# A change to a kernel

A Trainium2 kernel in Tile. Each change is traced through the code before it is run; then its result is given, and at the end why.

## The inputs

From the reference program:

~~~python
D_MODEL = 1024
BATCH = 1
SEQ = 256
DEPTH = 1
CHUNK = 64
EPS = 1e-6
GLA_HEADS = 4
GLA_DK = 128
GLA_DV = 128
GLA_LOWRANK = 16
GLA_TAU = 16.0
GLA_QK = GLA_HEADS * GLA_DK
GLA_V = GLA_HEADS * GLA_DV
SGU_GROUPS = 4
SGU_GROUP_DIM = 128
SGU_BLOCK = 128
SGU_W = SGU_GROUPS * SGU_GROUP_DIM
PEER_HEADS = 8
PEER_DKEY = 256
PEER_NKEYS = 128
PEER_TOPK = 16
PEER_EXPERTS = PEER_NKEYS * PEER_NKEYS
PEER_TOKEN_BLOCK = 128
IN_COLS = (GLA_QK, GLA_QK, GLA_V, GLA_V, GLA_LOWRANK, SGU_W, SGU_W, D_MODEL, D_MODEL)
IN_WIDTH = sum(IN_COLS)
GRID_W = 64
CTX_LEN = 256
RET_HEADS = 4
RET_DK = 256
RET_DV = 512
RET_CHUNK = 128
FOURIER_GROUPS = 4
FOURIER_DG = 256
D_FF = 2816
ROPE_BASE = 10000.0
N_MOD = 9
RET_QK = RET_HEADS * RET_DK
RET_V = RET_HEADS * RET_DV
FOURIER_W = FOURIER_GROUPS * FOURIER_DG
IN_COLS_2 = 2 * RET_QK + 2 * RET_V + FOURIER_W + 2 * D_MODEL
_drawn_inputs = setup_inputs
def setup_inputs(seed=0):
    out = dict(first_inputs(seed))
    for name, value in second_inputs(seed + 1).items():
        if name != "x":
            out[name + "_2"] = value
    return out
def setup_inputs(seed=0):
    import zlib
    import numpy as np
    out = dict(_drawn_inputs(seed))
    spreads = {}
    factors = {'gla_norm_g': 3.865,
     'sgu_ln_g': 6.014,
     'sgu_ln_b': 6.093,
     'sgu_b': 3.85,
     'final_g': 2.771,
     'c_ctx_2': 3.789,
     'b_ada_2': 3.154,
     'norm_ffn1_2': 8.0,
     'norm_mix_2': 8.0,
     'ret_gn_w_2': 25.823,
     'norm_ffn2_2': 31.095,
     'norm_final_2': 8.103}
    for name, (base, spread) in spreads.items():
        noise = np.random.default_rng([zlib.crc32(name.encode()), seed]).standard_normal(out[name].shape)
        drawn = base * np.exp(spread * noise) if base else spread * noise
        out[name] = __import__('jax').numpy.asarray(drawn.astype(out[name].dtype))
    for name, factor in factors.items():
        out[name] = (out[name] * factor).astype(out[name].dtype)
    return out
~~~

## The kernel

This version passes the check below. Parts that the changes do not touch are left out, as marked.

~~~python
from contextlib import ExitStack
import numpy as np
import concourse.bacc as _bacc
import concourse.bass as bass
import concourse.tile as _tile
from concourse import mybir
from concourse._compat import with_exitstack
from concourse.bass_utils import run_bass_kernel_spmd as _run
F32 = mybir.dt.float32
F32R = mybir.dt.float32r
F16 = mybir.dt.float16
U16 = mybir.dt.uint16
# ... lines 13 to 16 left out
P = 128
T = 256
D = 1024
KD = D // P
EPS = 1e-6
NEG = -3.0e38
NFF = 22
GSCALE = 16384.0
RAW = 3
# ... lines 26 to 38 left out
class Emit:
    def __init__(self, nc, raw, split, ahead_raw, ahead_split):
        self.nc, self.raw, self.split = nc, raw, split
# ... lines 42 to 44 left out
    def later(self, fn, n=0):
        self.late.append([n, fn])
# ... lines 47 to 53 left out
    def run(self, items, begin=None):
# ... lines 55 to 62 left out
                raws[nd] = self.raw.tile([P, 1024], F32, name="raw", tag="raw")
# ... lines 64 to 79 left out
        for kind, ap, fn in items:
# ... lines 81 to 108 left out
    out, k, acc = [], 0, 0.0
# ... lines 110 to 123 left out
def spread_by(a, b):
    total = sum(c for c, _ in b)
    out, j, done = [], 0, 0.0
# ... lines 127 to 145 left out
def body(ctx, tc, I, out):
    nc = tc.nc
    act, dve, pe, pool = nc.scalar, nc.vector, nc.tensor, nc.gpsimd
    const = ctx.enter_context(tc.tile_pool(name="const", bufs=1))
    rawp = ctx.enter_context(tc.tile_pool(name="rawp", bufs=RAW))
    splp = ctx.enter_context(tc.tile_pool(name="splp", bufs=3))
    npool = ctx.enter_context(tc.tile_pool(name="npool", bufs=1))
    psA = ctx.enter_context(tc.tile_pool(name="psA", bufs=4, space=PSUM))
    psB = ctx.enter_context(tc.tile_pool(name="psB", bufs=4, space=PSUM))
    ctx.enter_context(tc.manual_schedule())
    em = Emit(nc, rawp, splp, RAW, 3)
    def bankA():
        return psA.tile([P, 512], F32, name="acc", tag="acc")
    def bankB():
        return psB.tile([P, 512], F32, name="wk", tag="wk")
# ... lines 161 to 164 left out
    act.activation(out=dummy, in_=one, func=AF.Sqrt)
    def table(func):
        act.activation(out=dummy, in_=one, func=func)
    vec = const.tile([P, NVEC], F32, name="vec")
    modx = const.tile([P, 72], F32, name="modx")
    modc = const.tile([P, 40], F32, name="modc")
    def V(name):
        w = dict(VEC)[name]
        return vec[:, VOFF[name]:VOFF[name] + w]
    Sx = ExitStack()
    state = Sx.enter_context(tc.tile_pool(name="state", bufs=1))
# ... lines 176 to 180 left out
    ORDER = [1, 0, 3, 2, 5, 4, 7, 6]
    def mm3(o, whi, wlo, xhi, xlo, start, stop):
        pe.matmul(o, whi, xhi, start=start, stop=False)
        pe.matmul(o, whi, xlo, start=False, stop=False)
        pe.matmul(o, wlo, xhi, start=False, stop=stop)
    NSCR = {"pa": 6, "pb": 3, "pd": 4}
    def scr(wk, shape=(P, 512)):
        return wk.tile(list(shape), F32, name="scr", tag="scr", bufs=NSCR[wk.name])
    def norm_sq(x, wk):
        def squares():
            for j in range(4):
# ... lines 192 to 204 stand in the diff
        r2 = scr(wk)[:, :width]
        dve.reciprocal(out=r2, in_=r)
        return r2
    def apply_norm(x, r, gain, hi, lo, wk, shift=None, ks=range(KD)):
        late = []
        def low(k, n):
            if shift is None:
                dve.tensor_tensor(out=lo[:, k, :], in0=n, in1=hi[:, k, :], op=ALU.subtract)
            else:
                dve.scalar_tensor_tensor(out=lo[:, k, :], in0=n, scalar=shift[:, k:k + 1], in1=hi[:, k, :],
                                         op0=ALU.add, op1=ALU.subtract)
        for k in ks:
            n = wk.tile([P, T], F32, name="nn", tag="nn", bufs=2 if wk.name == "pb" else 3)
            dve.scalar_tensor_tensor(out=n, in0=x[:, k, :], scalar=gain[:, k:k + 1], in1=r,
                                     op0=ALU.mult, op1=ALU.mult)
            if shift is None:
                act.copy(hi[:, k, :], n)
            else:
                act.activation(out=hi[:, k, :], in_=n, func=AF.Identity, bias=shift[:, k:k + 1])
            late.append((k, n))
            if len(late) > 1:
                low(*late.pop(0))
        low(*late.pop(0))
    def parts(x, gain, y, wk, pairs=range(4), ready=None, qs=None):
        qs = [] if qs is None else qs
        late = []
        def low(d):
            dve.scalar_tensor_tensor(out=y[1][:, d, 0:T], in0=x[:, d, :], scalar=gain[:, d:d + 1], in1=y[0][:, d, 0:T],
                                     op0=ALU.mult, op1=ALU.subtract)
        for p in pairs:
            for d in (2 * p + 1, 2 * p):
                if ready is not None:
                    ready(d)
                act.activation(out=y[0][:, d, 0:T], in_=x[:, d, :], func=AF.Identity, scale=gain[:, d:d + 1])
                late.append(d)
                if len(late) > 1:
                    low(late.pop(0))
            qs.append(scr(wk))
            act.activation(out=qs[-1], in_=x[:, 2 * p:2 * p + 2, :].rearrange("p a t -> p (a t)"), func=AF.Square)
        low(late.pop(0))
        return qs
    def shift_parts(c0, y):
        sh = modx[:, c0:c0 + 8].unsqueeze(2).to_broadcast([P, KD, 2])
        act.copy(y[0][:, :, T:T + 2], sh)
        dve.tensor_tensor(out=y[1][:, :, T:T + 2], in0=sh, in1=y[0][:, :, T:T + 2], op=ALU.subtract)
    def root(ps, wk, scale=1.0 / D, bias=None):
        r = npool.tile([P, T], F32, name="rr", tag="rr", bufs=1)
        act.activation(out=r, in_=ps[:, :T], func=AF.Sqrt, bias=(eps if bias is None else bias)[:, 0:1], scale=scale)
        return r
    def before(aps, y, keep, key, bank, width=T + 2):
        def fn(sp):
            ps = [bank() for _ in sp]
            yh, yl = y()
            for k in ORDER:
                sl = slice(k * P, k * P + P)
                for (hi, lo), p in zip(sp, ps):
                    mm3(p[:, :width], hi[:, sl], lo[:, sl], yh[:, k, :width], yl[:, k, :width], k == ORDER[0],
                        k == ORDER[-1])
# ... lines 263 to 278 stand in the diff
        act.copy(hi, src)
        dve.tensor_tensor(out=lo, in0=src, in1=hi, op=ALU.subtract)
    def split_half(src, hi, lo):
        act.activation(out=hi, in_=src, func=AF.Copy, scale=0.5)
        dve.scalar_tensor_tensor(out=lo, in0=src, scalar=0.5, in1=hi, op0=ALU.mult, op1=ALU.subtract)
    def fm(ap, x, evac, bank=bankB):
        def fn(hi, lo):
            ps = bank()
            xh, xl = x()
            for k in range(KD):
                sl = slice(k * P, k * P + P)
                mm3(ps[:, :T], hi[:, sl], lo[:, sl], xh[:, k, :], xl[:, k, :], k == 0, k == KD - 1)
            em.later(lambda: evac(ps))
        return ("w", ap, fn)
    def fm2(aps, x, evacs, bank=bankB):
        def fn(sp):
            ps = [bank() for _ in sp]
            xh, xl = x()
            for k in range(KD):
                sl = slice(k * P, k * P + P)
                for (hi, lo), p in zip(sp, ps):
                    mm3(p[:, :T], hi[:, sl], lo[:, sl], xh[:, k, :], xl[:, k, :], k == 0, k == KD - 1)
            for p, e in zip(ps, evacs):
                em.later(lambda p=p, e=e: e(p))
        return ("w", list(aps), fn)
    def tm(aps, xs, evac, bank):
        box = {}
        items = []
        for u in range(4):
            def fn(hi, lo, u=u):
                if u == 0:
                    box["ps"] = [[bank() for _ in range(2)] for _ in xs]
                for kk in range(2):
                    k = 2 * u + kk
                    sl = slice(kk * 512, kk * 512 + 512)
                    for i, x in enumerate(xs):
                        xh, xl = x()
                        for t in range(2):
                            ts = slice(t * P, t * P + P)
                            o = box["ps"][i][t]
                            pe.matmul(o, xh[:, k, ts], hi[:, sl], start=k == 0, stop=False)
                            pe.matmul(o, xh[:, k, ts], lo[:, sl], start=False, stop=False)
                            pe.matmul(o, xl[:, k, ts], hi[:, sl], start=False, stop=k == KD - 1)
                if u == 3:
                    for i in range(len(xs)):
                        for t in range(2):
                            em.later(lambda i=i, t=t: evac(i, t, box["ps"][i][t]))
            items.append(("w", aps[u], fn))
        return items
    class Acc:
        def __init__(self):
            self.b = None
        def step(self, hi, lo, xh, xl, first, last):
            if first:
                self.b = [bankA() for _ in range(4)]
            for d in range(KD):
                sl = slice(d * P, d * P + P)
                o = self.b[d // 2][:, (d % 2) * T:(d % 2) * T + T]
# ... lines 337 to 378 stand in the diff
                mh, ml = hold.pop(("m", j))
                acc.step(hi, lo, mh, ml, j == 0, j == NFF - 1)
# ... lines 381 to 423 stand in the diff
    hT = {}
    S = {}
    A = ExitStack()
    pa = A.enter_context(tc.tile_pool(name="pa", bufs=1))
    hst = A.enter_context(tc.tile_pool(name="hst0", bufs=1))
    x0 = hst.tile([P, KD, T], F32, name="x0")
# ... lines 430 to 434 left out
    ones = const.tile([P, P], F32, name="ones")
    dve.memset(ones, 1.0)
    eps = const.tile([P, 1], F32, name="eps")
    dve.memset(eps, EPS)
    eps2 = const.tile([P, 1], F32, name="eps2")
    dve.memset(eps2, EPS * EPS)
# ... lines 441 to 470 left out
    for n in ("k1", "k2"):
        kT.append(state.tile([P, P], F32, name=n))
# ... lines 473 to 483 left out
        dve.reciprocal(out=S["r"], in_=S["r"])
# ... lines 485 to 500 left out
    sga = pa.tile([P, KD, T], F32, name="sga")
# ... lines 502 to 509 left out
        def f(i, t, ps):
            act.copy(dst[:, t, :], ps)
# ... lines 512 to 518 left out
    def ev_act(dst, func, scale=1.0):
        def f(j):
            def g(ps):
                act.activation(out=dst[:, j, :], in_=ps[:, :T], func=func, scale=scale)
            return g
# ... lines 524 to 547 left out
        def f():
            ps = bankB()
            pe.matmul(ps, maskL, la[:, t, :], start=True, stop=True)
            def g():
                e = scr(pa)
                act.activation(out=e, in_=ps, func=AF.Exp)
                dve.tensor_tensor(out=ktm[:, t, :], in0=e, in1=ktm[:, t, :], op=ALU.mult)
            em.later(g)
        return ("e", None, f)
    def gla_dec():
        ps = bankB()
# ... lines 559 to 609 left out
        def f():
            r = S["gr", p][:, a * T:a * T + T]
            dve.reciprocal(out=r, in_=r)
        return ("e", None, f)
    def gla_y(p):
        def f():
            o, r = S["go", p][0], S["gr", p]
            dve.tensor_tensor(out=o.rearrange("p a t -> p (a t)"), in0=o.rearrange("p a t -> p (a t)"), in1=r,
                              op=ALU.mult)
            for hh in range(2):
                h = 2 * p + hh
                dve.scalar_tensor_tensor(out=o[:, hh, :], in0=o[:, hh, :], scalar=V("gla_norm_g")[:, h:h + 1],
                                         in1=silr[:, h, :], op0=ALU.mult, op1=ALU.mult)
            split(o, ya[0][:, 2 * p:2 * p + 2, :], ya[1][:, 2 * p:2 * p + 2, :])
# ... lines 624 to 637 left out
        def f():
            mv, sd = S["mv", t], S["sd", t]
            dve.reciprocal(out=sd[:, 1:2], in_=sd[:, 0:1])
            n = scr(pa)
            dve.scalar_tensor_tensor(out=mv[:, 1:2], in0=mv[:, 0:1], scalar=-1.0, in1=sd[:, 1:2],
                                     op0=ALU.mult, op1=ALU.mult)
            act.activation(out=n, in_=gsv[:, t, :], func=AF.Identity, scale=sd[:, 1:2], bias=mv[:, 1:2])
            dve.tensor_tensor(out=n, in0=n, in1=rows["sgu_ln_g"], op=ALU.mult)
            dve.tensor_tensor(out=vn[:, t, :], in0=n, in1=rows["sgu_ln_b"], op=ALU.add)
        return ("e", None, f)
    def sgu_mix(p):
        def f():
            ps = bankB()
            for gg in range(2):
                g = 2 * p + gg
                for b in range(2):
                    c0 = gg * T + b * P
# ... lines 655 to 692 left out
    def branch(u, y, is_b):
        def fn(hi, lo):
            ps = bankB()
            for jj in range(2):
                for k in range(4):
                    sl = slice((jj * 4 + k) * P, (jj * 4 + k) * P + P)
# ... lines 699 to 719 left out
    def wout(k):
        def fn(hi, lo):
            accw.step(hi, lo, mh[:, k, :], ml[:, k, :], k == 0, k == KD - 1)
            if k == 1:
                table(AF.Sqrt)
            if k == KD - 1:
                wdone()
        return fn
    def wdone():
        def add(d):
# ... lines 730 to 734 left out
        dve.reciprocal(out=S["r"], in_=S["r"])
# ... lines 736 to 739 left out
    def ada(j, who):
        def fn(raw):
            for w in who:
                dst = modx if w == 0 else modc
                dve.tensor_tensor_reduce(out=raw, in0=raw, in1=CS[w], scale=1.0,
                                         scalar=V("b_ada_2")[:, j:j + 1], op0=ALU.mult, op1=ALU.add,
                                         accum_out=dst[:, j:j + 1])
        return ("r", I["ada"][j], fn)
    em.rows(pa, 2, 32)
    items = merge(main, [ada(j, (1,)) for j in range(32)], first=4, every=0.66)
# ... lines 750 to 758 left out
    def open_b():
        A.close()
        g0 = Gx.enter_context(tc.tile_pool(name="g0", bufs=1))
        B["G", 0] = g0.tile([P, 64, T], F32, name="G0")
        pb = Bx.enter_context(tc.tile_pool(name="pb", bufs=1))
# ... lines 764 to 775 left out
    def ctx_norm(name, c0):
# ... lines 777 to 789 left out
        def c(k0, k1):
            apply_norm(B["ctx"], st["r"], st["g"], B["n"][0], B["n"][1], B["p"], shift=modc[:, c0:c0 + 8],
                       ks=range(k0, k1))
        return [a, b, lambda: c(0, 3), lambda: c(3, 6), lambda: c(6, 8)]
    def ev_qc(j):
        def f(ps):
            q = B["p"].tile([P, T], F32, name="qc", tag="qc", bufs=3)
            act.copy(q, ps[:, :T])
            B["qc", j] = q
        return f
    def score(j):
        def f():
            q = B.pop(("qc", j))
            ps = bankB()
            for t in range(2):
                pe.matmul(ps[:, t * P:t * P + P], q[:, t * P:t * P + P], kT[j % 2], start=True, stop=True)
            def g():
                for t in range(2):
                    act.copy(B["s", j % 2, t][:, j // 2, :], ps[:, t * P:t * P + P])
            em.later(g)
# ... lines 810 to 823 left out
        def f():
            top16([(B["s", s_, t][:, h, :], B["v", s_, t][:, h, :], B["i", s_, t][:, h, :]) for s_ in range(2)], P)
# ... lines 826 to 828 left out
        def f():
            c = B["p"].tile([P, 8, 64], F32, name="cand", tag="cand", bufs=1)
            for a0, na, nb, c0 in SEG:
                dve.tensor_tensor(
                    out=c[:, :, c0:c0 + na * nb].rearrange("p h (a b) -> p h a b", a=na),
                    in0=B["v", 0, t][:, :, a0:a0 + na].unsqueeze(3).to_broadcast([P, 8, na, nb]),
                    in1=B["v", 1, t][:, :, 0:nb].unsqueeze(2).to_broadcast([P, 8, na, nb]), op=ALU.add)
            B["cand"] = c
        return ("e", None, f)
    def topc(t, h):
        def f():
            top16([(B["cand"][:, g, :], B["vals", t][:, g, :], B["ci", t][:, g, :]) for g in (h, h + 1)], 64)
        return ("e", None, f)
    def pick(t, s_):
        def a():
# ... lines 844 to 846 left out
            key = pb.tile([P, 8, 16], F16, name="pkey", tag="pkey", bufs=1)
            dve.tensor_copy(key, B["i", s_, t])
            if s_ == 0:
# ... lines 850 to 853 left out
                key = st
# ... lines 855 to 864 left out
        def b():
            pos, key = B["eq"]
# ... lines 867 to 871 left out
        def c():
            eq, key = B["eq"]
            eq4 = eq.rearrange("p (h k) a -> p h k a", h=8)
            dve.tensor_tensor(out=eq4, in0=eq4, in1=key.unsqueeze(2).to_broadcast([P, 8, 16, 16]), op=ALU.mult)
        def d():
            eq, key = B["eq"]
# ... lines 878 to 915 left out
    NG = 8
# ... lines 917 to 978 left out
        def f(ps):
            t = B["p"].tile([P, T], F32, name="qc", tag="qc", bufs=3)
            act.copy(t, ps[:, :T])
            act.dma_start(out=kD[:, c, :], in_=t)
        return f
    def ev_vc(h):
        def f(i, t, ps):
            v = scr(B["p"])
            center(ps, v, B["p"])
            pool.dma_start(out=vD[:, t, h, :], in_=v)
# ... lines 989 to 1056 left out
    def open_rows():
        Cgx.close()
        em.rows(Cx.enter_context(tc.tile_pool(name="prow", bufs=1)), 2, 112)
    accp = Acc()
    def expert_u(b):
        def fn(hi, lo):
            pc = C["p"]
            ps = bankB()
            xh, xl = hT["n2"]
            for k in range(KD):
                sl = slice(k * P, k * P + P)
# ... lines 1068 to 1074 left out
        return fn
    def ready(b, a):
        ah, al = apair()
        split(a, ah, al)
# ... lines 1079 to 1082 left out
        def f():
            a = C["e"][:, b - 64, :]
            dve.tensor_tensor(out=a, in0=a, in1=B["G", 1][:, b - 64, :], op=ALU.mult)
            ready(b, a)
        return ("e", None, f)
    def expert_v(b):
        def fn(hi, lo):
            ah, al = C.pop(("a", b))
            accp.step(hi, lo, ah, al, b == 0, b == P - 1)
            if b == P - 1:
                done_c()
        return fn
    E_ = {}
    Ex = ExitStack()
    def open_pd():
        Cx.close()
        Gx.close()
        Sx.close()
        pd = Ex.enter_context(tc.tile_pool(name="pd", bufs=1))
        E_["p"] = pd
        E_["x"] = pd.tile([P, KD, T], F32, name="x")
        h1 = pd.tile([P, KD, T], F32, name="h1")
# ... lines 1105 to 1120 stand in the diff
        return y[:, 0], y[:, 1]
    def done_c():
        pd, x, h1, fg = E_["p"], E_["x"], E_["h1"], V("final_g")
        def add(d):
# ... lines 1125 to 1154 stand in the diff
        return ("w", I["pv"][b], expert_v(b))
    oh, pl = zip(*[gbuild(1, g) for g in range(T // NG)])
    first = []
    after = {1: 0, 61: 31}
    after.update({2 * g: g for g in range(1, 31)})
    for b in range(64):
# ... lines 1161 to 1163 left out
        if b in after:
            g = after[b]
            first += [oh[g]] + ([pl[g - 1]] if g else [])
        if b == 62:
            first += [pl[31]]
# ... lines 1169 to 1175 left out
    last = [("e", None, open_pd), ev(P - 2), ("e", None, lambda: table(AF.Sqrt)), ev(P - 1)]
    adas = [ada(j, (0,)) for j in range(72)]
    items += [("e", None, open_c)] + first + spread(second[:-3], adas) + second[-3:] + last
    def gain_of(pl, name, c0):
        g = pl.tile([P, KD], F32, name="gain", tag="gain", bufs=3)
        dve.scalar_tensor_tensor(out=g, in0=modx[:, c0:c0 + 8], scalar=1.0, in1=V(name), op0=ALU.add, op1=ALU.mult)
        return g
    def half_gate(c0, factor):
        hg = E_["p"].tile([P, KD], F32, name="hg", tag="hg", bufs=2)
        dve.tensor_scalar(out=hg, in0=modx[:, c0:c0 + 8], scalar1=factor, scalar2=None, op0=ALU.mult)
        return hg
    def add_to_x(acc, hg):
        x = E_["x"]
        def add(d):
            dve.scalar_tensor_tensor(out=x[:, d, :], in0=acc.o(d), scalar=hg[:, d:d + 1], in1=x[:, d, :],
                                     op0=ALU.mult, op1=ALU.add)
        return add
    def x_parts(acc, name, c0, g0, factor, y):
        hg = half_gate(g0, factor)
        E_["g"] = gain_of(E_["p"], name, c0 + 8)
# ... lines 1196 to 1207 stand in the diff
    Mx, Kx, Ax = ExitStack(), ExitStack(), ExitStack()
    def open_d():
        pm = Mx.enter_context(tc.tile_pool(name="pm", bufs=1))
        M["p"] = pm
        M["sga"] = pm.tile([P, KD, T], F32, name="sga2")
        M["sgf"] = pm.tile([P, KD, T], F32, name="sgf2")
        M["f"] = pm.tile([P, 2, D], F32, name="ftm")
        M["y"] = [(pm.tile([P, 4, T], F32R, name=f"yh{n}"), pm.tile([P, 4, T], F32R, name=f"yl{n}")) for n in range(2)]
        pk = Kx.enter_context(tc.tile_pool(name="pk", bufs=1))
# ... lines 1217 to 1220 left out
        M["D"] = pk.tile([P, 4, 2, 384], F32, name="D")
# ... lines 1222 to 1224 left out
        pool.dma_start(out=M["dr"], in_=I["decay"].partition_broadcast(P))
        pool.dma_start(out=M["kc"], in_=kD)
        pool.dma_start(out=M["vc"], in_=vD)
        E_["fx"] = ExitStack()
        E_["fp"] = E_["fx"].enter_context(tc.tile_pool(name="pf", bufs=1))
    def f1_done(acc):
# ... lines 1231 to 1246 stand in the diff
        dve.tensor_scalar(out=m, in0=z, scalar1=0.0, scalar2=None, op0=ALU.min)
        a = pk.tile([P, 8], F32, name="da")
        dve.scalar_tensor_tensor(out=a, in0=m, scalar=2.0, in1=z, op0=ALU.mult, op1=ALU.subtract)
        act.activation(out=a, in_=a, func=AF.Exp)
        act.activation(out=a, in_=a, func=AF.Ln, bias=one[:, 0:1])
        lg = pk.tile([P, 8], F32, name="lg")
        dve.tensor_tensor(out=lg, in0=m, in1=a, op=ALU.subtract)
        M["lg"] = lg
    def decay_dist(s_):
        def f():
            pf = E_["fp"]
            w = pf.tile([P, 2, 384], F32, name="dw", tag="dw", bufs=1)
# ... lines 1259 to 1275 left out
    def decay(s_, h):
        def f():
            e = E_["fp"].tile([P, 2, 384], F32, name="dx", tag="dx", bufs=1)
            lg, w = M["lg"], M["dw"]
            for n in range(2):
                act.activation(out=e[:, n, :], in_=w[:, n, :], func=AF.Exp, scale=lg[:, n * 4 + h:n * 4 + h + 1])
            if s_ == 0:
                dve.tensor_tensor(out=e, in0=e, in1=M["dk"], op=ALU.mult)
                dve.tensor_tensor(out=M["D"][:, h, 0, :], in0=e[:, 0, :], in1=e[:, 1, :], op=ALU.add)
            else:
                dve.tensor_tensor(out=e[:, 0, :], in0=e[:, 0, :], in1=e[:, 1, :], op=ALU.add)
                dve.tensor_scalar(out=M["D"][:, h, 1, :], in0=e[:, 0, :], scalar1=1.0 / 16.0, scalar2=None, op0=ALU.mult)
        return ("e", None, f)
    def qk(h, which):
        def rot(ps):
            M["ps"] = ps
        def rot2(ps1):
            ps = [M["ps"], ps1]
            dst = M["kx"] if which else M["qx"]
            pd, rope = E_["p"], M["rope"]
            t = [scr(pd, (P, 2, T)) for _ in range(2)]
            for i in range(2):
                dve.tensor_tensor(out=t[i], in0=ps[i][:, :T].unsqueeze(1).to_broadcast([P, 2, T]), in1=rope,
                                  op=ALU.mult)
# ... lines 1300 to 1307 stand in the diff
            if h == t == 0:
                M["vx"] = M["k"].tile([P, 2, 4, 512], F32, name="vx", tag="vx", bufs=1)
            center(ps, M["vx"][:, t, h, :], E_["p"])
        return f
    def gunit(h, j):
        def ev(ps):
            act.activation(out=E_["h1"][:, 4 * (h % 2) + j, :], in_=ps[:, :T], func=AF.Silu)
            if j == 3:
                table(AF.Sqrt)
        return fm(I["wg"][4 * h + j], XN, ev)
    def att_s(h):
        def f():
            sc = M["r"].tile([P, 4, T], F32, name="sc", tag="sc", bufs=1)
            for p in range(2):
                ps = bankB()
# ... lines 1323 to 1328 left out
                for t in (1, 0):
                    m0 = P * (1 - t)
                    dve.tensor_tensor(out=sc[:, 2 * p + t, :], in0=ps[:, t * T:t * T + T],
                                      in1=M["D"][:, h, p, m0:m0 + T], op=ALU.mult)
            M["sc", h] = sc
        return ("e", None, f)
    def att_o(h):
        def f():
            sc = M.pop(("sc", h))
            pd = E_["p"]
# ... lines 1339 to 1363 left out
    def att_n(h):
        def f():
            ns, s = M.pop(("o", h))
            pd = E_["p"]
            p2 = bankB()
            pe.matmul(p2[:, :T], ones, s[:, :T], start=True, stop=False)
            pe.matmul(p2[:, :T], ones, s[:, T:], start=False, stop=True)
            r = rstd_of(p2, 512, T, pd)
            yh, yl = M["y"][h % 2]
            for p in range(2):
                n = ns[p]
                dve.tensor_tensor(out=n, in0=n, in1=r.unsqueeze(1).to_broadcast([P, 2, T]), op=ALU.mult)
                split(n, yh[:, 2 * p:2 * p + 2, :], yl[:, 2 * p:2 * p + 2, :])
        return ("e", None, f)
    accr = Acc()
    def pret(h, c):
        def fn(hi, lo):
            yh, yl = M["y"][h % 2]
            k = 4 * h + c
            accr.step(hi, lo, yh[:, c, :], yl[:, c, :], k == 0, k == 15)
            if k == 15:
                for d in ORDER:
                    dve.scalar_tensor_tensor(out=M["sga"][:, d, :], in0=M["sga"][:, d, :], scalar=1.0,
                                             in1=accr.o(d), op0=ALU.add, op1=ALU.mult)
        return fn
    def ev_f(g):
# ... lines 1390 to 1399 stand in the diff
        po = Kx.enter_context(tc.tile_pool(name="po", bufs=1))
        M["po"] = po
        M["csl"] = po.tile([P, 2, 512], F32, name="csl")
        M["cd"] = po.tile([P, 2, 2, T], F32, name="cd")
        pool.dma_start(out=M["csl"], in_=I["tab"][:, 512:1536].rearrange("p (a t) -> p a t", a=2))
        pool.dma_start(out=M["cd"], in_=I["tab"][:, 1536:2560].rearrange("p (s a t) -> p s a t", s=2, a=2))
        M["fo"] = npair(po, "fo")
        M["m"] = npair(po, "m")
    def four1(g, a):
        def f():
            ps = bankB()
            c = 2 * g + a
            for t in range(2):
                pe.matmul(ps, M["f"][:, t, c * P:c * P + P], M["csl"][:, t, :], start=t == 0, stop=t == 1)
            q = M["po"].tile([P, 512], F32, name="pq", tag="pq", bufs=4)
            act.copy(q, ps)
            M["pq", c] = q
        return ("e", None, f)
    def four2(g):
        def f():
            ps = bankB()
# ... lines 1421 to 1427 left out
            q = scr(E_["p"], (P, 2, T))
            act.copy(q.rearrange("p a t -> p (a t)"), ps)
            split(q, M["fo"][0][:, 2 * g:2 * g + 2, :], M["fo"][1][:, 2 * g:2 * g + 2, :])
        return ("e", None, f)
    def ev_four(j):
        def f(ps):
            t = scr(E_["p"])[:, :T]
            dve.scalar_tensor_tensor(out=t, in0=M["sgf"][:, j, :], scalar=1.0, in1=ps[:, :T],
                                     op0=ALU.add, op1=ALU.mult)
            dve.tensor_tensor(out=t, in0=t, in1=M["sga"][:, j, :], op=ALU.add)
            em.later(lambda: split_half(t, M["m"][0][:, j, :], M["m"][1][:, j, :]))
        return f
    accm = Acc()
    def mixout(k):
        def fn(hi, lo):
            accm.step(hi, lo, M["m"][0][:, k, :], M["m"][1][:, k, :], k == 0, k == KD - 1)
# ... lines 1444 to 1450 stand in the diff
        Mx.close()
        E_["fp"] = E_["fx"].enter_context(tc.tile_pool(name="pf2", bufs=1))
    def f2_done(acc):
        add = add_to_x(acc, half_gate(64, 0.5))
        for d in ORDER:
            add(d)
        x, pd = E_["x"], E_["p"]
        r = rstd_of(norm_sq(x, pd), D, T, pd)
        for d in range(KD):
            o = pd.tile([P, T], F32, name="nn", tag="nn", bufs=3)
# ... lines 1461 to 1473 stand in the diff
        items += tm(I["wv"][4 * h:4 * h + 4], [XN], ev_v(h), bankA)
    for h in range(4):
# ... lines 1476 to 1483 stand in the diff
    items += [att_o(0)] + gu[1][:1] + [att_s(1), att_n(0)] + gu[1][1:] + [att_o(1)] + pr[0]
    items += [att_s(2), att_n(1)] + gu[2] + [att_o(2)] + pr[1]
    items += [att_s(3), att_n(2)] + gu[3] + [att_o(3)] + pr[2][:1] + [att_n(3)] + pr[2][1:]
    items += [("e", None, open_four), four1(0, 0), four1(0, 1)] + pr[3]
    items += [four1(1, 0), four1(1, 1), four2(0), four1(2, 0), four1(2, 1), four2(1), four1(3, 0), four1(3, 1),
# ... lines 1489 to 1495 stand in the diff
def _cols(w):
    c = w.shape[1] // P
    return w.reshape(KD, P, c, P).transpose(2, 1, 0, 3).reshape(c, P, 1024)
def _moving(w):
    c = w.shape[1] // 512
# ... lines 1501 to 1518 left out
def _arrays(x):
    w_in = x["w_in"][0]
    seg = lambda a, b: w_in[:, a:b]
    alr = np.concatenate([seg(2048, 2064), np.zeros((D, P - 16), np.float32)], 1)
# ... lines 1523 to 1529 left out
    w2 = x["w_in_2"][0]
# ... lines 1531 to 1557 left out
def _program(arrays):
    nc = _bacc.Bacc("TRN2", target_bir_lowering=False, num_devices=1)
    aps = {n: nc.dram_tensor(n + "_dram", v.shape, F32, kind="ExternalInput").ap() for n, v in arrays.items()}
# ... lines 1561 to 1570 left out
~~~

## The check

Each version is built for the chip and then run in the instruction-level simulator with its race detector on. The run must end, and the outputs must be finite and agree with the reference within bounds. A version can fail by a data race, a semaphore race, a deadlock, NaN or inf, wrong values, a read of memory that it has not written, or a refusal by the build. The simulator fills memory that was never written with NaN and refuses most reads of bytes that still belong to an earlier tile. Tile gives a tile its slot at its first write; tiles of one tag take their slots in the order in which the code first writes them, while other ready work may be reordered; a deadlock over slots is found when the kernel is built. The race detector takes semaphore waits and drains, with what follows from them, as order. Queue order serves between TensorE's matmuls and transposes, except in the row-tile case below; on another engine it does not order a compute instruction's write after an earlier compute instruction's read, whatever the distance. It also counts as data races, when nothing orders them, two engines on one PSUM bank and 32-partition quadrant, reads included; two matmuls from different row tiles of one tiling mode into one bank and quadrant; and two Pool instructions in which different Q7 cores both read or both write the same 16 partitions, the cores being counted from each operand's start partition. A wait on an engine's compute instruction covers its earlier compute instructions. Most reads of SBUF or PSUM bytes last written under another tensor's name are refused, padding included.

## Change 1, to the kernel above

~~~diff
--- before.py
+++ after.py
@@ -192,13 +192,16 @@
                 q = scr(wk)
                 act.activation(out=q, in_=x[:, 2 * j:2 * j + 2, :].rearrange("p a t -> p (a t)"), func=AF.Square)
                 yield q
-        return ones_sum(squares())
+        return ones_sum(list(squares()))
     def ones_sum(qs):
-        ps = bankB()
+        ps = bankA() if len(qs) == 1 else bankB()
         for j, q in enumerate(qs):
             for a in range(2):
-                pe.matmul(ps[:, :T], ones, q[:, a * T:a * T + T], start=j + a == 0, stop=j + a == 4)
+                pe.matmul(ps[:, :T], ones, q[:, a * T:a * T + T], start=j + a == 0, stop=a == 1 and j == len(qs) - 1)
         return ps
+    def qsum(qs):
+        for a, b in ((0, 1), (2, 3), (0, 2)):
+            dve.tensor_tensor(out=qs[a], in0=qs[a], in1=qs[b], op=ALU.add)
     def rstd_of(ps, n, width, wk):
         r = scr(wk)[:, :width]
         act.activation(out=r, in_=ps[:, :width], func=AF.Sqrt, bias=eps[:, 0:1], scale=1.0 / n)
@@ -263,16 +266,29 @@
             for n, p in enumerate(ps):
                 keep["b", key, n] = p
         return ("w", list(aps), fn)
+    def befores(aps, y, keep, key, bank, width=T + 2):
+        def unit(n):
+            def fn(hi, lo):
+                ps = bank()
+                yh, yl = y()
+                for k in ORDER:
+                    sl = slice(k * P, k * P + P)
+                    mm3(ps[:, :width], hi[:, sl], lo[:, sl], yh[:, k, :width], yl[:, k, :width], k == ORDER[0],
+                        k == ORDER[-1])
+                keep["b", key, n] = ps
+            return ("w", aps[n], fn)
+        return [unit(n) for n in range(2)]
     def shifted(ps, wk):
         c = wk.tile([P, 1], F32, name="dc", tag="dc", bufs=4)
         dve.tensor_copy(c, ps[:, T:T + 1])
         return c
     def normed(x, gain, hi, lo, wk, shift=None):
         apply_norm(x, rstd_of(norm_sq(x, wk), D, T, wk), gain, hi, lo, wk, shift)
-    def npair(pl, tag):
-        hi = pl.tile([P, KD, T], F32R, name=tag + "hi", tag=tag + "hi")
-        lo = pl.tile([P, KD, T], F32R, name=tag + "lo", tag=tag + "lo")
-        return hi, lo
+    def npair(pl, tag, width=T):
+        full = T + 2 if pl is npool else T
+        hi = pl.tile([P, KD, full], F32R, name=tag + "hi", tag=tag + "hi")
+        lo = pl.tile([P, KD, full], F32R, name=tag + "lo", tag=tag + "lo")
+        return hi[:, :, :width], lo[:, :, :width]
     def apair():
         return [npool.tile([P, T], F32R, name=n, tag=n, bufs=2) for n in ("ah", "al")]
     def split(src, hi, lo):
@@ -337,42 +353,58 @@
                 mm3(o, hi[:, sl], lo[:, sl], xh, xl, first and d % 2 == 0, last and d % 2 == 1)
         def o(self, d):
             return self.b[d // 2][:, (d % 2) * T:(d % 2) * T + T]
-    def ffn(w13, w2, x, wk, done, pre, rest=None, after=()):
+    def ffn(w13, w2, x, wk, done, pre, rest=None):
         acc = Acc()
         hold = {}
         items = []
-        def gate(j, ps):
+        W = T if rest is None else T + 2
+        def gate(j):
             w = wk()
+            pa_, pb_ = hold.pop(("ps", j, 0)), hold.pop(("ps", j, 1))
             s = w.tile([P, T], F32, name=pre + "s", tag=pre + "s", bufs=2)
-            act.activation(out=s, in_=ps[:, 0:T], func=AF.Silu)
-            dve.tensor_tensor(out=s, in0=s, in1=ps[:, T:], op=ALU.mult)
+            if rest is None:
+                act.activation(out=s, in_=pa_, func=AF.Silu)
+                dve.tensor_tensor(out=s, in0=s, in1=pb_, op=ALU.mult)
+            else:
+                ca, cb = shifted(pa_, w), shifted(pb_, w)
+                u = E_["p"].tile([P, T], F32, name="nn", tag="nn", bufs=3)
+                dve.tensor_tensor(out=s, in0=pa_[:, :T], in1=E_["r"], op=ALU.mult)
+                act.activation(out=s, in_=s, func=AF.Silu, bias=ca)
+                dve.tensor_tensor(out=u, in0=pb_[:, :T], in1=E_["r"], op=ALU.mult)
             def low():
+                if rest is not None:
+                    dve.scalar_tensor_tensor(out=s, in0=u, scalar=cb[:, 0:1], in1=s, op0=ALU.add, op1=ALU.mult)
                 hold["m", j] = apair()
                 split(s, *hold["m", j])
                 if j == NFF - 1:
                     table(AF.Sqrt)
             em.later(low)
+        def banks(j, half):
+            if rest is not None:
+                hold["ps", j, half] = bankB()
+            elif ("ps", j, 1 - half) not in hold:
+                ps = bankB()
+                hold["ps", j, 0], hold["ps", j, 1] = ps[:, 0:T], ps[:, T:]
+            return hold["ps", j, half][:, :W]
         def up0(sp):
-            ps = bankB()
+            ps = [banks(0, n) for n in range(2)]
             xh, xl = x()
-            for k in range(KD):
+            for i, k in enumerate(ORDER):
                 sl = slice(k * P, k * P + P)
                 for n, (hi, lo) in enumerate(sp):
-                    mm3(ps[:, n * T:n * T + T], hi[:, sl], lo[:, sl], xh[:, k, :], xl[:, k, :],
-                        k == 0 and n == 0, k == KD - 1 and n == 1)
-            em.later(lambda: gate(0, ps))
+                    mm3(ps[n], hi[:, sl], lo[:, sl], xh[:, k, :], xl[:, k, :],
+                        i == 0 and (n == 0 or rest is not None), i == KD - 1 and (n == 1 or rest is not None))
+            if rest is None:
+                em.later(lambda: gate(0))
         def up(j, half):
             def fn(hi, lo):
-                if half == 1:
-                    hold["ps", j] = bankB()
-                ps = hold["ps", j]
+                ps = banks(j, half)
                 xh, xl = x()
-                c0 = half * T
                 for k in range(KD):
                     sl = slice(k * P, k * P + P)
-                    mm3(ps[:, c0:c0 + T], hi[:, sl], lo[:, sl], xh[:, k, :], xl[:, k, :], k == 0, k == KD - 1)
+                    mm3(ps, hi[:, sl], lo[:, sl], xh[:, k, :], xl[:, k, :], k == 0, k == KD - 1)
                 if half == 0:
-                    em.later(lambda: gate(j, ps))
+                    em.later(lambda: gate(j))
             return fn
         def down(j):
             def fn(hi, lo):
@@ -381,43 +413,24 @@
                 if j == NFF - 1:
                     done(acc)
             return fn
-        def gate_b(j):
-            w = wk()
-            pa_, pb_ = hold["b", j, 0], hold["b", j, 1]
-            ca, cb = shifted(pa_, E_["p"]), shifted(pb_, E_["p"])
-            s = w.tile([P, T], F32, name=pre + "s", tag=pre + "s", bufs=2)
-            dve.tensor_tensor(out=s, in0=pa_[:, :T], in1=E_["r"], op=ALU.mult)
-            act.activation(out=s, in_=s, func=AF.Silu, bias=ca)
-            u = E_["p"].tile([P, T], F32, name="nn", tag="nn", bufs=3)
-            dve.tensor_tensor(out=u, in0=pb_[:, :T], in1=E_["r"], op=ALU.mult)
-            def low():
-                dve.scalar_tensor_tensor(out=s, in0=u, scalar=cb[:, 0:1], in1=s, op0=ALU.add, op1=ALU.mult)
-                hold["m", j] = apair()
-                split(s, *hold["m", j])
-            em.later(low)
-        n0 = 1
+        def begun():
+            rest()
+            em.later(lambda: gate(0), 1)
+        items.append(("w", [w13[0], w13[NFF]], up0))
         if rest is not None:
-            n0 = 2
-            for j in range(2):
-                items.append(before([w13[j], w13[NFF + j]], lambda: E_["y"], hold, j,
-                                    bankB if j == 0 else bankA))
-                if j == 0:
-                    items.append(("e", None, rest))
-            items += list(after) + [("e", None, lambda: gate_b(0)), ("e", None, lambda: gate_b(1))]
-        for j in range(NFF):
-            if j < n0:
-                if rest is None:
-                    items.append(("w", [w13[0], w13[NFF]], up0))
-            elif rest is not None and j == 2:
-                items += [("w", w13[NFF + j], up(j, 1)), ("w", w13[j], up(j, 0))]
-                items += [("w", w2[n], down(n)) for n in range(2)]
-            else:
-                items.append(("w", w13[NFF + j], up(j, 1)))
-                items.append(("w", w13[j], up(j, 0)))
-                if j < NFF - 1:
-                    items.append(("w", w2[j - 1], down(j - 1)))
-        last = items[-3:]
-        items[-3:] = last[1:] + last[:1]
+            items.append(("e", None, begun))
+        for j in range(1, NFF):
+            items.append(("w", w13[NFF + j], up(j, 1)))
+            items.append(("w", w13[j], up(j, 0)))
+            if rest is None and j < NFF - 1:
+                items.append(("w", w2[j - 1], down(j - 1)))
+            elif rest is not None and 1 < j < NFF - 1:
+                items.append(("w", w2[j - 2], down(j - 2)))
+        if rest is None:
+            last = items[-3:]
+            items[-3:] = last[1:] + last[:1]
+        else:
+            items.append(("w", w2[NFF - 3], down(NFF - 3)))
         items.append(("w", w2[NFF - 2], down(NFF - 2)))
         items.append(("w", w2[NFF - 1], down(NFF - 1)))
         return items
@@ -1105,16 +1118,15 @@
         E_["h1"] = h1
         pool.dma_start(out=h1, in_=hD)
         fg = V("final_g")
-        w = pd.tile([P, KD], F32, name="w", tag="gain", bufs=3)
+        w = pd.tile([P, KD], F32, name="w")
         dve.tensor_tensor(out=w, in0=fg, in1=fg, op=ALU.mult)
         dve.tensor_scalar(out=w, in0=w, scalar1=EPS, scalar2=None, op0=ALU.add)
-        E_["w"] = E_["x"][:, 0:4, :].rearrange("p a (b i) -> p (a b) i", i=P)
-        dve.tensor_copy(E_["w"], w.unsqueeze(2).to_broadcast([P, KD, P]))
+        E_["w"] = w
         g = gain_of(pd, "norm_ffn1_2", 8)
         dve.tensor_tensor(out=g, in0=g, in1=fg, op=ALU.mult)
         E_["g"] = g
         open_d()
-        E_["y"] = ypair(M["k"], "vx")
+        E_["y"] = npair(npool, "n", T + 2)
         shift_parts(0, E_["y"])
     def ypair(pl, tag):
         y = pl.tile([P, 2, KD, T + 2], F32R, name="y", tag=tag, bufs=1)
@@ -1125,30 +1137,45 @@
             dve.tensor_tensor(out=h1[:, d, :], in0=accp.o(d), in1=h1[:, d, :], op=ALU.add)
         E_["q"] = parts(h1, E_["g"], E_["y"], pd, ready=add)
     def rest_c():
-        pd, h1, qs = E_["p"], E_["h1"], E_["q"]
-        ps = bankB()
+        pd, x, h1, qs, fg = E_["p"], E_["x"], E_["h1"], E_["q"], V("final_g")
+        w = E_["w"]
         for k in range(KD):
-            pe.matmul(ps[:, :T], E_["w"][:, k, :], qs[k // 2][:, (k % 2) * T:(k % 2) * T + T], start=k == 0,
-                      stop=k == KD - 1)
-        E_["r"] = root(ps, pd, bias=eps2)
-        table(AF.Silu)
-        dve.reciprocal(out=E_["r"], in_=E_["r"])
-        E_["n"] = npair(npool, "n")
-        apply_norm(h1, E_["r"], E_["g"], E_["n"][0], E_["n"][1], pd, shift=modx[:, 0:8])
-    def x_c():
-        pd, x, h1, fg = E_["p"], E_["x"], E_["h1"], V("final_g")
-        s1 = ones_sum(E_["q"])
-        def rest(n):
+            q = qs[k // 2][:, (k % 2) * T:(k % 2) * T + T]
+            if k < 2:
+                dve.tensor_scalar(out=x[:, k, :], in0=q, scalar1=w[:, k:k + 1], scalar2=None, op0=ALU.mult)
+            else:
+                dve.scalar_tensor_tensor(out=x[:, k % 2, :], in0=q, scalar=w[:, k:k + 1], in1=x[:, k % 2, :],
+                                         op0=ALU.mult, op1=ALU.add)
+        def sum_n():
+            E_["r"] = root(ones_sum([x[:, 0:2, :].rearrange("p a t -> p (a t)")]), pd, bias=eps2)
+            table(AF.Silu)
+            dve.reciprocal(out=E_["r"], in_=E_["r"])
+        em.later(sum_n)
+        def x_c(n):
             if n == 0:
-                E_["r1"] = rstd_of(s1, D, T, pd)
+                qsum(qs)
+            elif n == 1:
+                s1 = ones_sum(qs[:1])
+                E_["r1"] = scr(pd)[:, :T]
+                act.activation(out=E_["r1"], in_=s1[:, :T], func=AF.Sqrt, bias=eps[:, 0:1], scale=1.0 / D)
+                table(AF.Silu)
+            elif n == 2:
+                dve.reciprocal(out=E_["r1"], in_=E_["r1"])
             else:
-                for d in range(3 * n - 3, min(3 * n, KD)):
+                for d in range(2 * n - 6, 2 * n - 4):
                     dve.scalar_tensor_tensor(out=x[:, d, :], in0=h1[:, d, :], scalar=fg[:, d:d + 1], in1=E_["r1"],
                                              op0=ALU.mult, op1=ALU.mult)
-            if n < 3:
+            if n < 6:
                 return
-        for n in range(4):
-            em.later(lambda n=n: rest(n), n + 1)
+        for n in range(7):
+            em.later(lambda n=n: x_c(n), n + 8)
+    def late_norm(x, c0, n0):
+        def f(d):
+            if d == 0:
+                E_["n"] = npair(npool, "n")
+            apply_norm(x, E_["r"], E_["g"], E_["n"][0], E_["n"][1], E_["p"], shift=modx[:, c0:c0 + 8], ks=[d])
+        for d in range(KD):
+            em.later(lambda d=d: f(d), n0 + d)
     def eu(b):
         return ("w", I["pu"][b], expert_u(b))
     def ev(b):
@@ -1196,12 +1223,13 @@
         E_["y"] = y()
         shift_parts(c0, E_["y"])
         E_["q"] = parts(E_["x"], E_["g"], E_["y"], E_["p"], ready=add_to_x(acc, hg))
-    def x_rest(c0):
-        E_["r"] = root(ones_sum(E_["q"]), E_["p"])
-        table(AF.Silu)
-        dve.reciprocal(out=E_["r"], in_=E_["r"])
-        E_["n"] = npair(npool, "n")
-        apply_norm(E_["x"], E_["r"], E_["g"], E_["n"][0], E_["n"][1], E_["p"], shift=modx[:, c0:c0 + 8])
+    def x_rest():
+        qsum(E_["q"])
+        def f():
+            E_["r"] = root(ones_sum(E_["q"][:1]), E_["p"])
+            table(AF.Silu)
+            dve.reciprocal(out=E_["r"], in_=E_["r"])
+        em.later(f)
     def XN():
         return E_["n"]
     M = {}
@@ -1231,16 +1259,24 @@
         x_parts(acc, "norm_mix_2", 24, 16, 0.5, lambda: ypair(M["k"], "vx"))
         E_["fx"].close()
         M["r"] = Ax.enter_context(tc.tile_pool(name="pr", bufs=1))
-    def gates_b(n):
-        def f():
-            for j in range(2):
-                ps = M["b", n, j]
-                c = shifted(ps, E_["p"])
-                dve.tensor_scalar(out=c, in0=c, scalar1=0.5, scalar2=None, op0=ALU.mult)
-                u = E_["p"].tile([P, T], F32, name="nn", tag="nn", bufs=3)
-                dve.tensor_tensor(out=u, in0=ps[:, :T], in1=E_["r"], op=ALU.mult)
-                act.activation(out=M["sga"][:, 2 * n + j, :], in_=u, func=AF.Tanh, scale=0.5, bias=c)
-        return ("e", None, f)
+    def ev_gate(name, j):
+        def f(ps):
+            pd = E_["p"]
+            c = pd.tile([P, 1], F32, name="dc", tag="dc", bufs=4)
+            dve.tensor_scalar(out=c, in0=ps[:, T:T + 1], scalar1=0.5, scalar2=None, op0=ALU.mult)
+            u = pd.tile([P, T], F32, name="nn", tag="nn", bufs=3)
+            dve.tensor_tensor(out=u, in0=ps[:, :T], in1=E_["r"], op=ALU.mult)
+            act.activation(out=M[name][:, j, :], in_=u, func=AF.Tanh, scale=0.5, bias=c)
+        return f
+    def unit_y(ap, evac):
+        def fn(hi, lo):
+            ps = bankB()
+            yh, yl = E_["y"]
+            for k in ORDER:
+                sl = slice(k * P, k * P + P)
+                mm3(ps[:, :T + 2], hi[:, sl], lo[:, sl], yh[:, k, :], yl[:, k, :], k == ORDER[0], k == ORDER[-1])
+            em.later(lambda: evac(ps))
+        return ("w", ap, fn)
     def decay_logs():
         pk, z = M["k"], M["dr"]
         m = pk.tile([P, 8], F32, name="dm")
@@ -1300,8 +1336,6 @@
             dve.tensor_tensor(out=dst[:, 2 * h, :], in0=t[0][:, 0, :], in1=t[1][:, 1, :], op=ALU.subtract)
             dve.tensor_tensor(out=dst[:, 2 * h + 1, :], in0=t[0][:, 1, :], in1=t[1][:, 0, :], op=ALU.add)
         c = 8 * which + 2 * h
-        if which and h == 0:
-            return [fm2(I["wqk"][c:c + 2], XN, [rot, rot2])]
         return [fm(I["wqk"][c], XN, rot), fm(I["wqk"][c + 1], XN, rot2)]
     def ev_v(h):
         def f(i, t, ps):
@@ -1390,10 +1424,6 @@
         def f(i, t, ps):
             act.copy(M["f"][:, t, g * 512:g * 512 + 512], ps)
         return f
-    def ev_sig(name, j):
-        def f(ps):
-            act.activation(out=M[name][:, j, :], in_=ps[:, :T], func=AF.Tanh, scale=0.5)
-        return f
     def open_four():
         Ax.close()
         Kx.close()
@@ -1444,7 +1474,7 @@
             if k == 1:
                 table(AF.Sqrt)
             if k == KD - 1:
-                x_parts(accm, "norm_ffn2_2", 48, 40, 1.0, lambda: ypair(M["po"], "y"))
+                x_parts(accm, "norm_ffn2_2", 48, 40, 1.0, lambda: npair(npool, "n", T + 2))
         return fn
     def open_f2():
         Kx.close()
@@ -1461,13 +1491,20 @@
             dve.scalar_tensor_tensor(out=o, in0=x[:, d, :], scalar=V("norm_final_2")[:, d:d + 1], in1=r,
                                      op0=ALU.mult, op1=ALU.mult)
             nc.sync.dma_start(out=out[:, d, :], in_=o)
-    f1 = ffn(I["f13a"], I["f2a"], XN, lambda: E_["fp"], f1_done, "x", rest_c, [("e", None, x_c)])
+    YN = lambda: E_["y"]
+    f1 = ffn(I["f13a"], I["f2a"], YN, lambda: E_["fp"], f1_done, "x", rest_c)
     dc = [("e", None, decay_logs), decay_dist(0)] + [decay(0, h) for h in range(4)]
     dc += [decay_dist(1)] + [decay(1, h) for h in range(4)]
     items += f1[:12] + spread(f1[12:56], dc) + f1[56:]
     YB = lambda: E_["y"]
-    items += [before(I["wga"][0:2], YB, M, 0, bankB), ("e", None, lambda: x_rest(24)),
-              before(I["wga"][2:4], YB, M, 1, bankA), gates_b(0), gates_b(1)]
+    def mix_first():
+        x_rest()
+        for j in range(2):
+            em.later(lambda j=j: ev_gate("sga", j)(M["b", 0, j]))
+        late_norm(E_["x"], 24, 3)
+    items += [before(I["wga"][0:2], lambda: E_["y"], M, 0, bankB), ("e", None, mix_first)]
+    items += [unit_y(I["wga"][j], ev_gate("sga", j)) for j in range(2, 8)]
+    items += [unit_y(I["wgf"][j], ev_gate("sgf", j)) for j in range(8)]
     for h in range(4):
         items += qk(h, 1)
     for h in range(4):
@@ -1476,8 +1513,6 @@
         items += qk(h, 0)
     for g in range(2):
         items += tm(I["wf"][4 * g:4 * g + 4], [XN], ev_f(g), bankA)
-    items += [fm(I["wga"][j], XN, ev_sig("sga", j)) for j in range(4, 8)]
-    items += [fm(I["wgf"][j], XN, ev_sig("sgf", j)) for j in range(8)]
     gu = [[gunit(h, j) for j in range(4)] for h in range(4)]
     pr = [[("w", I["pr"][4 * h + c], pret(h, c)) for c in range(4)] for h in range(4)]
     items += gu[0][:2] + [att_s(0)] + gu[0][2:]
@@ -1489,7 +1524,8 @@
               four2(2), four2(3)]
     items += [fm(I["pf"][j], lambda: M["fo"], ev_four(j)) for j in range(8)]
     items += [("w", I["wo2"][k], mixout(k)) for k in range(8)]
-    items += ffn(I["f13b"], I["f2b"], XN, lambda: E_["fp"], f2_done, "x", lambda: x_rest(48), [("e", None, open_f2)])
+    items.append(("e", None, open_f2))
+    items += ffn(I["f13b"], I["f2b"], YN, lambda: E_["fp"], f2_done, "x", x_rest)
     em.run(items, begin)
     E_["fx"].close()
     Ex.close()
~~~

### Trace

1. The hunks in order.
- `norm_sq` passes a list instead of a generator. `ones_sum` takes a psA bank when `len(qs) == 1`, and its stop flag changes. `qsum` is new.
- `befores` is new and has no printed caller. `npair` gives npool tiles a T+2 pitch and returns slices.
- `ffn` is rewritten: `banks`, `gate`, `begun`, and `down(j - 2)` when `rest` is given.
- `open_pd`: `w` becomes a small own tile, and `y` moves to npool tags `nhi`/`nlo`.
- `rest_c`: the weighted sum moves to DVE with x[:, 0:2] as scratch. `x_c` runs in 7 delayed pieces, and `late_norm` is new.
- `x_rest` is deferred. `gates_b` and `ev_sig` become `ev_gate` and `unit_y`. The fm2 case of `qk` is dropped.
- `open_f2` runs before the second ffn. The item lists follow.

2. Stop flags in `ones_sum`. With four qs, j runs 0..3 and a runs 0..1. Start holds at j=0, a=0 only, and stop at j=3, a=1. With one q, start is at a=0 and stop at a=1. The group is sound.

3. `list(squares())`: what does it do to the scr slots? Before, the generator yielded q0, then the matmuls on q0 were written, then q1 was made. Now all four `q = scr(wk)` tiles are written by ACT before any matmul reads q0. `NSCR = {"pa": 6, "pb": 3, "pd": 4}`. With pa, 4 of 6 fit. With pd, 4 of 4 fit, and the later `r = scr(wk)` in `rstd_of` waits for q0, whose matmuls are by then written, so that closes. With pb, q3 needs a slot from q0, q1 or q2. Those are released only by the ones matmuls, which come after the fourth Square. A write waits on a reader that is later in program order, so no slot ever comes free: a deadlock at build.

4. Is `norm_sq` called with pb? `apply_norm` has `bufs=2 if wk.name == "pb"`, and `ctx_norm` calls it with `B["p"]` and `st["r"]`, so a norm of the context does run in that pool. The pieces `a` and `b` that compute `st["r"]` lie in left-out lines 777 to 789. The printed lines make a call of `norm_sq(B["ctx"], B["p"])` likely but do not show it.

5. psA in the first ffn. It has `bufs=4`, and `Acc.step` on `first` takes four `bankA()`. The items run up0, begun, up(1,1), up(1,0), up(2,1), up(2,0), down(0), and so on. So `down(0)` is the fifth item after `begun`, and it holds all four slots until `f1_done` reads them.
- `sum_n` is queued with delay 0. accp's banks were read by `add` in `done_c`, so its bank is free.
- `x_c(1)` is queued with delay 1 + 8 = 9 and calls `ones_sum(qs[:1])`, which has length 1 and so calls `bankA()`.

If the delay counts items, this call comes after `down(0)` and before `f1_done`. A fifth acc tile then waits for banks whose later matmuls stand behind it in PE order, which is again a deadlock. The count is made in the left-out lines 47 to 79. Two ticks per item would place the call about when `down(0)` comes, so this step is not certain on its own.

6. The psB count in the same ffn. up0 takes 2 banks, up(1,·) takes 2, and up(2,1) needs a fifth. `gate(0)` has delay 1 after `begun`, and up(2,1) is the third item after it, so its reads of the first two banks are written earlier. In the middle, `gate(j)` follows up(j,0), and the banks of j come back before j+2. At the end, gate(21) and its `low` have down(19) and down(20) before down(21).

7. `banks` without `rest`. up0: banks(0,0) allocates and sets both halves; banks(0,1) finds `("ps", 0, 0)` and reuses it. up(j,1) allocates and up(j,0) reuses. In up0 only n=0 has start at i=0. The first n=1 matmul finds the bits cleared by that start and overwrites, as the Trainium skill's PSUM page describes for first_mm. For up(j,0), its start clears the bits of a half that is already complete, and the data stay.

8. `npair` and the single `nhi`/`nlo` slots. `open_pd` comes after every expert_u in `last`, so the earlier readers of that slot are written before. In f1, `y` is read by the up units. The mix `late_norm` then takes the slot after f1's last up. XN is first read at qk, 14 units after `mix_first`, with delays 3 to 10. At mixout(7) `y` takes it again, after the gunit and wf reads. `shift_parts` writes columns T:T+2 and `parts` writes 0:T, so the `width=T+2` matmuls read only written bytes.

9. The scratch in `rest_c`: k=0 and 1 write x[:, 0] and x[:, 1] first, and k=2..7 accumulate into k % 2. `sum_n` reads them before `x_c(3)` overwrites x. `qsum` changes qs[0] and qs[2] only after those DVE reads. `E_["r1"] = scr(pd)` is a fifth pd tile, but q0's matmuls precede its first write.

10. `open_f2` moved earlier. `E_["y"]` now lives in npool, so closing Kx does not take it away. `M["m"]` is last read by mixout(7), which is written before. The ypair on tag `vx` is read by `unit_y` before ev_v first writes the new vx.

11. Operands of the new code: each DVE operation has at most one PSUM tensor input, GpSimd touches no PSUM, and `shifted` and `ev_gate` write SBUF. The growth in SBUF is small.

12. Weighing. Arithmetic, flags and lifetimes come out sound. Two places ask a pool for one more live slot than it has: four scr tiles against pb's three, met first if the context norm uses `norm_sq`, and a fifth acc bank under a live accumulator in f1. Each rests partly on left-out lines, but both point the same way. The forecast is a slot deadlock found when the kernel is built.

Verdict before the run: it deadlocks (chance of passing: 17 in 100).

### Result

The version deadlocked.

~~~text
DeadlockException: Deadlock detected!
Tile dw_18192 (needed by I-18193, InstIota from kernel.py::1307) is waiting for a slot of tag 'dw' (without tag= or offset=, a tile's tag is its name) of pool 'pf' (bufs=1); all of that tag's slots are held by dw_17458.
Tile acc_17179 (needed by I-17180, InstMatmult from kernel.py::200) is waiting for a slot of tag 'acc' (without tag= or offset=, a tile's tag is its name) of pool 'psA' (bufs=4); all of that tag's slots are held by acc_16969, acc_16970, acc_16971, acc_16972.
Tile raw_17337 (needed by I-17338, InstDMACopy from kernel.py::64) is waiting for a slot of tag 'raw' (without tag= or offset=, a tile's tag is its name) of pool 'rawp' (bufs=3); all of that tag's slots are held by raw_17218, raw_17255, raw_17288.
If the tiles on a line above must be live at the same time, raise bufs= for their tag or give some of them another tag.
  line 1603, in kernel: nc = _program(arrays)
  line 1598, in _program: with _tile.TileContext(nc) as tc:
~~~

## Trying a fix

Step 5 found this fault. The PE write of `acc_17179` is the `ones_sum(qs[:1])` matmul in `x_c(1)`; `acc_16969` to `acc_16972` are the four psA banks of f1's `Acc`, held until `f1_done`. The `dw` and `raw` lines are likely work stalled behind it. That sum must draw from psB.

~~~diff
--- before.py
+++ after.py
@@ -194,6 +194,8 @@
                 yield q
         return ones_sum(list(squares()))
-    def ones_sum(qs):
-        ps = bankA() if len(qs) == 1 else bankB()
+    def ones_sum(qs, bank=None):
+        if bank is None:
+            bank = bankA if len(qs) == 1 else bankB
+        ps = bank()
         for j, q in enumerate(qs):
             for a in range(2):
@@ -1156,5 +1158,5 @@
                 qsum(qs)
             elif n == 1:
-                s1 = ones_sum(qs[:1])
+                s1 = ones_sum(qs[:1], bankB)
                 E_["r1"] = scr(pd)[:, :T]
                 act.activation(out=E_["r1"], in_=s1[:, :T], func=AF.Sqrt, bias=eps[:, 0:1], scale=1.0 / D)
~~~

The late sum no longer asks psA for a fifth bank. In psB at most two banks of one gate and one of the next half should await readers, so the sum is the fourth, and its Sqrt read follows at once. The other single sums come while no accumulator is live and keep psA. Step 3's pb concern did not appear although that phase comes earlier. The remaining risks are the left-out queue order and a later fault in the mix or second ffn. Chance of passing: 82 in 100.

The patched version passed the check.

The run confirms that with `s1` in psB the build no longer deadlocks, and no second fault shows; the patched version was not run on a chip. The patch cures the fault and gives up only the psA bank that the change gave to this one sum; the rest of the change stays. "That sum must draw from psB" is too strong: a delay that puts `x_c(1)` before `down(0)` could keep psA. The forecast's count of psB banks rests on left-out queue lines.

## Why change 1 failed

The rule, more live tiles of a tag than its `bufs`, comes from the message. It becomes a deadlock here because the four banks come free only when `f1_done` reads them, and that follows matmuls written after the waiting one on TensorE. In the kernel before the change every `ones_sum` used `bankB()`, so no such sum asked psA for a bank while an accumulator held it.

On a chip. The build stops while the instructions are being ordered, so no program exists and nothing reaches a chip.

The trace in hindsight. Step 5 found the real cause but left it "not certain on its own", because the delay count stands in left-out lines. The result settles that doubt: the call falls while the accumulator holds its four banks. Step 12's "Two places ask a pool for one more live slot" is false as a count of faults: the patched version keeps `ones_sum(list(squares()))` and `NSCR` with pb at 3, and it passed. Step 4's "likely" call of `norm_sq` in pb was a guess over unprinted lines. Step 3's "so no slot ever comes free" does not follow even if such a call exists: the matmuls that read q0 run on TensorE and need no fourth Square, so they can go ahead and free q0's slot while ScalarE waits. A reader later in program order makes a deadlock only if it cannot run until the waiting write has, as with the accumulator's matmuls behind the stuck one on TensorE. So the pass does not tell whether the call exists. The recounted numbers of step 5, delay 9 and fifth item, stand.

To carry over. When a helper shared by several callers takes its tile from another pool, check each call, delayed ones included, against what holds that pool's slots at that point: here an accumulator held all four psA banks.
